# A change to a kernel

A Trainium2 kernel in Tile. Each change is traced through the code before it is run; then its result is given, and at the end why.

## The inputs

From the reference program:

~~~python
D_MODEL = 2048
BATCH = 1
SEQ = 256
DEPTH = 1
SB_HEADS = 16
SB_HEAD_DIM = 128
SB_BLOCK = 128
GDN_HEADS = 16
GDN_K_DIM = 128
GDN_V_DIM = 128
GDN_CONV = 4
GDN_CHUNK = 64
D_FF = -(-8 * D_MODEL // (3 * 256)) * 256
EPS = 1e-6
D_SB = SB_HEADS * SB_HEAD_DIM
D_GDN_K = GDN_HEADS * GDN_K_DIM
D_GDN_V = GDN_HEADS * GDN_V_DIM
D_GDN_QKV = 2 * D_GDN_K + D_GDN_V
IN_SPLITS = (D_SB, D_SB, D_SB, D_GDN_QKV, D_GDN_V, GDN_HEADS, GDN_HEADS, D_MODEL, D_MODEL)
IN_OFFSETS = tuple(int(o) for o in np.cumsum(IN_SPLITS)[:-1])
D_IN = int(sum(IN_SPLITS))
kernel_name = 'hybrid_stickbreak_gdn_adaln_block'
_drawn_inputs = setup_inputs
def setup_inputs(seed: int = 0) -> dict:
    key = jax.random.key(seed)
    ks = jax.random.split(key, 20)
    f32 = jnp.float32
    nrm = lambda k, shape, s: jax.random.normal(k, shape, f32) * s
    gain = lambda k, shape: 1.0 + 0.02 * jax.random.normal(k, shape, f32)
    dt = jnp.exp(jax.random.uniform(ks[10], (DEPTH, GDN_HEADS), f32, np.log(1e-3), np.log(1e-1)))
    return {
        'x': nrm(ks[0], (BATCH, SEQ, D_MODEL), 1.0),
        'c': nrm(ks[1], (BATCH, D_MODEL), 1.0),
        'w_mod': nrm(ks[2], (DEPTH, D_MODEL, 6 * D_MODEL), 0.5 * D_MODEL ** -0.5),
        'b_mod': nrm(ks[3], (DEPTH, 6 * D_MODEL), 0.02),
        'norm1_w': gain(ks[4], (DEPTH, D_MODEL)),
        'w_in': nrm(ks[5], (DEPTH, D_MODEL, D_IN), D_MODEL ** -0.5),
        'q_norm_w': gain(ks[6], (DEPTH, SB_HEAD_DIM)),
        'k_norm_w': gain(ks[7], (DEPTH, SB_HEAD_DIM)),
        'conv_w': nrm(ks[8], (DEPTH, GDN_CONV, D_GDN_QKV), GDN_CONV ** -0.5),
        'a_log': jnp.log(jax.random.uniform(ks[9], (DEPTH, GDN_HEADS), f32, 1.0, 16.0)),
        'dt_bias': dt + jnp.log(-jnp.expm1(-dt)),
        'o_norm_w': gain(ks[11], (DEPTH, GDN_V_DIM)),
        'p_a': nrm(ks[12], (DEPTH, D_SB, D_MODEL), D_SB ** -0.5),
        'p_b': nrm(ks[13], (DEPTH, D_GDN_V, D_MODEL), D_GDN_V ** -0.5),
        'w_out': nrm(ks[14], (DEPTH, D_MODEL, D_MODEL), D_MODEL ** -0.5),
        'norm2_w': gain(ks[15], (DEPTH, D_MODEL)),
        'w_gate': nrm(ks[16], (DEPTH, D_MODEL, D_FF), D_MODEL ** -0.5),
        'w_up': nrm(ks[17], (DEPTH, D_MODEL, D_FF), D_MODEL ** -0.5),
        'w_down': nrm(ks[18], (DEPTH, D_FF, D_MODEL), D_FF ** -0.5),
    }
def setup_inputs(seed=0):
    import zlib
    import numpy as np
    out = dict(_drawn_inputs(seed))
    spreads = {}
    factors = {'b_mod': 2.701,
     'norm1_w': 8.0,
     'q_norm_w': 22.054,
     'k_norm_w': 21.933,
     'a_log': 2.87,
     'o_norm_w': 8.0,
     'norm2_w': 8.0}
    for name, (base, spread) in spreads.items():
        noise = np.random.default_rng([zlib.crc32(name.encode()), seed]).standard_normal(out[name].shape)
        drawn = base * np.exp(spread * noise) if base else spread * noise
        out[name] = __import__('jax').numpy.asarray(drawn.astype(out[name].dtype))
    for name, factor in factors.items():
        out[name] = (out[name] * factor).astype(out[name].dtype)
    return out
~~~

## The kernel

This version passes the check below. Parts that the changes do not touch are left out, as marked.

~~~python
from collections import deque
from contextlib import ExitStack
import numpy as np
import concourse.bass as bass
import concourse.tile as tile
from concourse import mybir
F32 = mybir.dt.float32
F32R = mybir.dt.float32r
AF = mybir.ActivationFunctionType
ALU = mybir.AluOpType
AX = mybir.AxisListType
PSUM = bass.MemoryType.PSUM
P = 128
D = 2048
T = 256
NB = T // P
KT = D // P
H = 16
HG = 4
NG = H // HG
DFF = 5632
EPS = 1e-6
RAWS = 6
PUMP_G2 = 1.4
PUMP_GL = 1.1
PUMP_S = 1.0
PUMP_GA = 1.6
BGF = 120
AHEAD = 2
H2 = 5
F_G = 1
F_BV = 1
ORD = 1
ORD2 = 0
LEVELS = (2, 4, 8, 16, 32)
ISD = float(128 ** -0.5)
OFF_SBQ, OFF_SBK, OFF_SBV = 0, 2048, 4096
OFF_GQ, OFF_GK, OFF_GV = 6144, 8192, 10240
OFF_Z, OFF_BA, OFF_GA, OFF_GB = 12288, 14336, 14368, 16416
def shape_constants():
    r = np.arange(P)[:, None]
    c = np.arange(P)[None, :]
    q = np.arange(64)[None, :]
    cols = [
        (r == c),
        np.ones((P, P)),
        (r <= c),
        (r > c),
        -1.0 * (r > c),
        -np.ones((P, P)),
        (r < c),
        ((r % 2 == 1) & (c == r - 1)),
    ]
    cols += [((r // s) == 2 * (q // s)) for s in LEVELS]
    return np.ascontiguousarray(np.concatenate([np.asarray(m, np.float32) for m in cols], axis=1))
class Job:
    def __init__(self, w, c0, act, done, kt=KT, chan=False, pump=2, hooks=None, before=None, tag="acc", kb=0):
        self.w, self.c0, self.act, self.done = w, c0, act, done
        self.kt, self.chan, self.pump = kt, chan, pump
        self.hooks = hooks or {}
        self.before = before
        self.tag, self.kb = tag, kb
def body(tc, cst, x, c, w_mod, b_mod, norm1_w, w_in, q_norm_w, k_norm_w, conv_w, a_log, dt_bias,
         o_norm_w, p_a, p_b, w_out, norm2_w, w_gate, w_up, w_down, out, dbg=None):
    nc = tc.nc
    ctx = ExitStack()
    x, w_mod, b_mod, w_in, p_a, p_b, w_out, w_gate, w_up, w_down, out, conv_w = (
        t[0] for t in (x, w_mod, b_mod, w_in, p_a, p_b, w_out, w_gate, w_up, w_down, out, conv_w))
    xv = x.rearrange("(b p) d -> p b d", p=P)
    cp = ctx.enter_context(tc.tile_pool(name="cp", bufs=1))
    wp = ctx.enter_context(tc.tile_pool(name="wp", bufs=1))
    big = ctx.enter_context(tc.tile_pool(name="big", bufs=6))
    ps = ctx.enter_context(tc.tile_pool(name="ps", bufs=4, space=PSUM))
    def bank(name, tag="ms"):
        return ps.tile([P, 512], F32, tag=tag, name=name)
    def s16(name, dt=F32):
        return big.tile([P, 16, T], dt, tag="s16", name=name)
    def mm(o, lhsT, rhs, start=True, stop=True):
        nc.tensor.matmul(o, lhsT=lhsT, rhs=rhs, start=start, stop=stop, skip_group_check=True)
    def tt(o, a, b, op):
        nc.vector.tensor_tensor(out=o, in0=a, in1=b, op=op)
    def stt(o, a, s, b, op0, op1, **kw):
        nc.vector.scalar_tensor_tensor(out=o, in0=a, scalar=s, in1=b, op0=op0, op1=op1, **kw)
    def act(o, i, f, **kw):
        nc.scalar.activation(out=o, in_=i, func=f, **kw)
    def f32(t):
        return t.bitcast(F32)
    cs = cp.tile([P, 8 * P + 64 * len(LEVELS)], F32, name="cs")
    nc.sync.dma_start(out=cs, in_=cst)
    ident, ones, triU, triL, negtriL, negones, maskS, m1 = (cs[:, i * P:(i + 1) * P] for i in range(8))
    xmask = [cs[:, 8 * P + 64 * i:8 * P + 64 * (i + 1)] for i in range(len(LEVELS))]
    rmask = cp.tile([P, 4, P], F32R, name="rmask")
    for i, m in enumerate((triU, negtriL, negones, ones)):
        nc.scalar.copy(out=rmask[:, i], in_=m)
    triUr, negtriLr, negonesr, onesr = (rmask[:, i] for i in range(4))
    xm = [m.bitcast(mybir.dt.uint32) for m in xmask]
    def tr(o, i):
        nc.tensor.transpose(o, i, ident)
    rows = cp.tile([P, P], F32, name="rows")
    crow = cp.tile([96, 2, P], F32, name="crow")
# ... lines 101 to 106 left out
    nc.sync.dma_start(out=rows[50:51], in_=o_norm_w)
    act(rows[32:48], rows[32:48], AF.Silu)
    cols = cp.tile([P, 64], F32, name="cols")
    pb = bank("pb_cols")
    tr(pb[:, 0:P], rows)
    nc.vector.tensor_copy(out=cols, in_=pb[:, 0:64])
    n1c, n2c, cc = cols[:, 0:16], cols[:, 16:32], cols[:, 32:48]
    onc = cols[:, 50:51]
    qkw = cp.tile([P, 2], F32, name="qkw")
    nc.vector.tensor_scalar(out=qkw[:, 0:1], in0=cols[:, 48:49], scalar1=ISD, scalar2=None, op0=ALU.mult)
    nc.vector.tensor_copy(out=qkw[:, 1:2], in_=cols[:, 49:50])
    half = cp.tile([P, 16], F32, name="half")
    nc.gpsimd.memset(half, -0.5)
    def rsqrt(o, i):
        nc.gpsimd.tensor_tensor(out=o, in0=i, in1=half[:, 0:o.shape[-1]], op=ALU.pow)
    def mod_steps(i, acc, tag, width, bufs):
# ... lines 123 to 125 left out
        parts = [(k, j) for k in range(KT) for j in range(0, D, width)]
        tiles = {}
        def load(n):
            k, j = parts[n]
            t = wp.tile([P, width], F32, tag=tag, name=f"wm{i}_{n}", bufs=bufs)
            nc.sync.dma_start(out=t, in_=w_mod[k * P:(k + 1) * P, v0 + j:v0 + j + width])
            tiles[n] = t
        load(0)
        for n, (k, j) in enumerate(parts):
            if n + 1 < len(parts):
                load(n + 1)
            t = tiles.pop(n)
            stt(acc[:, j:j + width], t, cc[:, k:k + 1], acc[:, j:j + width], ALU.mult, ALU.add)
            yield
    def mod_cols(acc, o):
        for j in range(2):
            b = bank("pb_mod")
            for i in range(8):
                k = 8 * j + i
                mm(b[:, i * 64:(i + 1) * 64], acc[:, k * P:(k + 1) * P], ones[:, 0:64])
            nc.vector.tensor_copy(out=o[:, 8 * j:8 * j + 8], in_=b[:, 0:512:64])
            yield
    def mod_bcast(acc, o, pool):
        for j in range(4):
            sl = slice(j * 512, (j + 1) * 512)
            hi = pool.tile([P, 512], F32R, tag="c2", name="bch", bufs=4)
            lo = pool.tile([P, 512], F32R, tag="c2", name="bcl", bufs=4)
            nc.scalar.copy(out=hi, in_=acc[:, sl])
            tt(lo, acc[:, sl], f32(hi), ALU.subtract)
            yield
            b = bank("pb_bc")
            mm(b, onesr, hi, True, False)
            mm(b, onesr, lo, False, True)
            nc.scalar.copy(out=o[:, sl], in_=b)
            yield
    chains = deque()
    tph = {}
    credit = [0.0]
    def pump(n):
        credit[0] = min(credit[0] + n, 3.0) if n < 100 else n
        n = int(credit[0])
        credit[0] -= n
        while n > 0 and chains:
            try:
                next(chains[0])
                n -= 1
            except StopIteration:
                chains.popleft()
    def drain():
        while chains:
            pump(1000)
    background = deque()
    def pump_bg(n=1):
        while n > 0 and background and "tp" in tph:
            try:
                next(background[0])
                n -= 1
            except StopIteration:
                background.popleft()
    guard = []
    def order():
        if ORD:
            g = tc.manual_schedule(engines={mybir.EngineType.PE})
            g.__enter__()
            guard.append(g)
    def unorder():
        while guard:
            guard.pop().__exit__(None, None, None)
    def run_jobs(jobs, bg_every=0, outer=(), bg_from=0):
        steps = [(j, q) for group in outer for q in range(group[0].kt // 2) for j in group]
        n_outer = len(steps)
        steps += [(j, q) for j in jobs for q in range(j.kt // 2)]
        ns = len(steps)
        raws, splits = {}, {}
        def load(n):
            j, q = steps[n]
            r = wp.tile([P, 2, 512], F32, tag="raw", name="raw", bufs=RAWS)
            nc.sync.dma_start(out=r, in_=j.w[j.kb * P + q * 256:j.kb * P + (q + 1) * 256, j.c0:j.c0 + 512].rearrange("(k p) n -> p k n", p=P))
            raws[n] = r
        def split(n):
            r = raws.pop(n)
            wh = wp.tile([P, 2, 512], F32R, tag="wh", name="wh", bufs=3)
            wl = wp.tile([P, 2, 512], F32R, tag="wl", name="wl", bufs=3)
            nc.scalar.copy(out=wh, in_=r)
            tt(wl, r, f32(wh), ALU.subtract)
            splits[n] = (wh, wl)
        for n in range(min(RAWS - 1, ns)):
            load(n)
        for n in range(AHEAD):
            split(n)
        tick = 0
        for n, (j, q) in enumerate(steps):
            if n + RAWS - 1 < ns:
                load(n + RAWS - 1)
            if n == n_outer and (outer or ORD2):
                order()
            if n + AHEAD < ns:
                split(n + AHEAD)
            if q == 0:
                if j.before:
                    j.before()
                j.acc = [bank("acc", j.tag) for _ in range(2)]
            wh, wl = splits.pop(n)
            acc = j.acc
            for kk in range(2):
                k = q * 2 + kk
                if k in j.hooks:
                    j.hooks[k]()
                ah, al = j.act()
                ka = j.kb + k
                first, last = k == 0, k == j.kt - 1
                if j.chan:
                    for cb in range(4):
                        o = acc[cb // 2][:, (cb % 2) * T:(cb % 2 + 1) * T]
                        s = slice(cb * P, (cb + 1) * P)
                        mm(o, wh[:, kk, s], ah[:, ka], first and cb % 2 == 0, False)
                        mm(o, wh[:, kk, s], al[:, ka], False, False)
                        mm(o, wl[:, kk, s], ah[:, ka], False, last)
                else:
                    for b in range(NB):
                        s = slice(b * P, (b + 1) * P)
                        mm(acc[b], ah[:, ka, s], wh[:, kk], first, False)
                        mm(acc[b], al[:, ka, s], wh[:, kk], False, False)
                        mm(acc[b], ah[:, ka, s], wl[:, kk], False, last)
                if n < n_outer and sums:
                    next(sums[0], None)
                    if tick % 3 == 0:
                        next(sums[0], None)
                pump(j.pump)
                tick += 1
                if bg_every and tick >= bg_from and tick % bg_every == 0:
                    pump_bg()
            if q == j.kt // 2 - 1:
                j.done(acc)
    tps_cm = tc.tile_pool(name="tps", bufs=1, reuse_waits="tile")
    tps = tps_cm.__enter__()
    acc01 = big.tile([P, 2, D], F32, tag="s16", name="acc01")
    accb = big.tile([P, 2, D], F32, tag="s16", name="accb")
    nc.gpsimd.memset(acc01, 0.0)
    nc.sync.dma_start(out=acc01[0:1, 0], in_=b_mod[D:2 * D].rearrange("(o d) -> o d", o=1))
    nc.sync.dma_start(out=acc01[0:1, 1], in_=b_mod[0:D].rearrange("(o d) -> o d", o=1))
    mcols = cp.tile([P, 4, KT], F32, name="mcols")
    pieces = ((0, 4), (4, 4), (8, 4), (12, 2), (14, 2))
    def u_sums(pi):
        k0, kn = pieces[pi]
        c0, cn = k0 * P, kn * P
        kg = 4 // kn
        for g in range(KT // kg):
            t = tps.tile([P, 2, kg, cn], F32, tag="smod", name="smod", bufs=9)
            for n, v0 in enumerate((D, 0)):
                nc.gpsimd.dma_start(out=t[:, n], in_=w_mod[g * kg * P:(g + 1) * kg * P, v0 + c0:v0 + c0 + cn]
                                    .rearrange("(k p) n -> p k n", p=P))
            for kk in range(kg):
                k = kg * g + kk
                a = (acc01, accb)[k % 2][:, :, c0:c0 + cn]
                if k == 1:
                    nc.vector.tensor_scalar(out=a, in0=t[:, :, kk], scalar1=cc[:, k:k + 1], scalar2=None, op0=ALU.mult)
                else:
                    stt(a, t[:, :, kk], cc[:, k:k + 1], a, ALU.mult, ALU.add)
            yield
        kr = slice(k0, k0 + kn)
        pm = bank("pb_mod")
        for n in range(2):
            for i in range(kn):
                o = pm[:, 64 * (4 * n + i):64 * (4 * n + i + 1)]
                mm(o, acc01[:, n, c0 + i * P:c0 + (i + 1) * P], ones[:, 0:64], True, False)
                mm(o, accb[:, n, c0 + i * P:c0 + (i + 1) * P], ones[:, 0:64], False, True)
        stt(mcols[:, 0, kr], pm[:, 0:64 * kn:64], 1.0, n1c[:, kr], ALU.add, ALU.mult)
# ... lines 294 to 298 left out
    xs = big.tile([P, NB, D], F32, tag="s16", name="xs")
    nc.sync.dma_start(out=xs, in_=xv)
    wba = tps.tile([P, KT, 32], F32, name="wba")
    nc.sync.dma_start(out=wba, in_=w_in[:, OFF_BA:OFF_BA + 32].rearrange("(k p) n -> p k n", p=P))
    for i in range(2):
        nc.sync.dma_start(out=crow[:, i], in_=conv_w.rearrange("a (k p) -> (a k) p", p=P)[i * 96:(i + 1) * 96])
    adt = cp.tile([P, 2, H], F32, name="adt")
    nc.sync.dma_start(out=adt[:, 0], in_=a_log.partition_broadcast(P))
    nc.sync.dma_start(out=adt[:, 1], in_=dt_bias.partition_broadcast(P))
    cw = cp.tile([P, 2, 96], F32, name="cw")
# ... lines 309 to 313 left out
    ss = cp.tile([P, 4, 8], F32, name="ss")
# ... lines 315 to 318 left out
    rstd1 = cp.tile([P, 2], F32, name="rstd1")
# ... lines 320 to 329 left out
    wbah = tps.tile([P, KT, 32], F32R, name="wbah")
    wbal = tps.tile([P, KT, 32], F32R, name="wbal")
    nc.scalar.copy(out=wbah, in_=wba)
    tt(wbal, wba, f32(wbah), ALU.subtract)
    uh, ul = s16("uh", F32R), s16("ul", F32R)
    uact = lambda: (uh, ul)
    pba = []
    def u_piece(pi):
# ... lines 338 to 340 left out
        if pi + 1 < len(pieces):
            sums.append(u_sums(pi + 1))
        for k in range(k0, k0 + kn, 2):
            for i in range(2):
# ... lines 345 to 348 left out
            tt(ul[:, k2], xT[:, k2], f32(uh[:, k2]), ALU.subtract)
        if not pba:
            pba.append(bank("pb_ba"))
        o = pba[0][0:32, 0:T]
        for k in range(k0, k0 + kn):
# ... lines 354 to 356 left out
    beta = cp.tile([P, NB, H], F32, name="beta")
    gt = cp.tile([P, NB, H], F32, name="gt")
    gth = cp.tile([P, NB, H], F32R, name="gth")
    gtl = cp.tile([P, NB, H], F32R, name="gtl")
    egc = cp.tile([P, NB, H], F32, name="egc")
    edec = cp.tile([P, H], F32, name="edec")
    def gdn_scalars():
        baT = cp.tile([32, T], F32, name="baT")
# ... lines 365 to 368 left out
        ba = cp.tile([P, NB, 32], F32, name="ba")
        nc.vector.tensor_copy(out=ba, in_=pt[:, 0:64].rearrange("p (b n) -> p b n", b=NB))
        gs = cp.tile([P, 4, NB, H], F32, name="gs")
        ea = cp.tile([P, H], F32, name="ea")
# ... lines 373 to 391 left out
    def bc(v, n=P):
        return v.unsqueeze(2).to_broadcast([P, v.shape[1], n])
    def mid(v, n):
        return v.unsqueeze(1).to_broadcast([P, n, v.shape[1]])
    def four(b):
        return b.rearrange("p (h n) -> p h n", h=4)
    def conv_done(dst, blk, part=None):
        def done(acc):
            if part is not None:
                for i in range(2):
                    tt(part[:, i], acc[i], part[:, i], ALU.add)
                acc = [part[:, i] for i in range(2)]
            for cb in range(4):
                ch = blk * 4 + cb
                src = acc[cb // 2][:, (cb % 2) * T:(cb % 2 + 1) * T]
                d = dst[:, cb]
                w = lambda tap: cwv[:, tap * 48 + ch:tap * 48 + ch + 1]
                act(d, src, AF.Copy, scale=w(3))
                for tap in (2, 1, 0):
                    s = 3 - tap
                    stt(d[:, s:], src[:, :T - s], w(tap), d[:, s:], ALU.mult, ALU.add)
            act(dst, dst, AF.Silu)
        return done
    GDN_ORDER = ("K0 D0 K1 KK0 D1 T0 V0 X0 KK1 Q0 T1 X0 V1 Q0 A0 X0 X1 Q0 Q1 B0 X0 X1 A1 Q0 Q1 B1 X0 X1 . Q0 Q1 . "
                 "Y0 X1 . W0 Q1 . U0 X1 . S0 Q1 . S1 Y1 O0 . W1 R1 . U1 . . O1 . E1").split()
    def gdn_chain(g, qT, kT, vT):
        hs = slice(g * HG, (g + 1) * HG)
        wA, wB = (big.tile([P, 4, 1024], F32, tag="s16", name=f"gw{i}") for i in range(2))
        sysv = lambda t: t.rearrange("p (s n) -> p s n", n=P)
        bv, L, Dm, attT = (sysv(wA[:, i]) for i in range(4))
        U, Tm = (sysv(wB[:, i]) for i in range(2))
        tp = tph["tp"]
        obp = tph["obp"]
        X = wB[:, 2, 0:512].rearrange("p (s n) -> p s n", n=64)
        u0 = four(wB[:, 2, 512:1024])
        u0e = four(wB[:, 3, 0:512])
        k0 = four(wB[:, 3, 512:1024])
        rr = tp.tile([P, 2, 16], F32, tag="rr", name="rr", bufs=2)
        r = rr[:, 1]
        rq, rk = r[:, 0:8], r[:, 8:16]
        co = tp.tile([P, 3, 8], F32, tag="co", name="co", bufs=2)
        brk, nbrk2, bge = co[:, 0], co[:, 1], co[:, 2, 0:4]
        sso = tp.tile([P, 4, 8], F32, tag="sso", name="sso", bufs=2)
        flat = lambda t: t.rearrange("p s n -> p (s n)")
        h2 = lambda n, dt=F32: four(tp.tile([P, 512], dt, tag="h2", name=n, bufs=H2))
        level = [0, 0]
# ... lines 438 to 440 left out
        def gates(c):
            Gh, Gl = h2("Gh", F32R), h2("Gl", F32R)
            for h in range(HG):
                hh = g * HG + h
                if F_G:
                    act(Gh[:, h], triL, AF.Copy, scale=f32(gth)[:, c, hh:hh + 1])
                    act(Gl[:, h], triL, AF.Copy, scale=f32(gtl)[:, c, hh:hh + 1])
            if not F_G:
                tt(Gh, mid(triL, HG), bc(f32(gth)[:, c, hs]), ALU.mult)
                tt(Gl, mid(triL, HG), bc(f32(gtl)[:, c, hs]), ALU.mult)
            hold["G", c] = Gh, Gl
        def step(op, c):
# ... lines 453 to 455 left out
            lo4 = slice(c * 256, (c + 1) * 256)
            ph = lambda b, h: b[:, h * P:(h + 1) * P]
            if op in "KT":
                src, n0 = (kT, 8) if op == "K" else (qT, 0)
                b = bank("pb_" + op)
                for h in range(HG):
                    tr(ph(b, h), src[:, h, ts])
                if op == "K" and c == 0:
                    nc.scalar.copy(out=k0, in_=four(b))
                j = h2("sqj")
                for h in range(HG):
                    n = n0 + c * HG + h
# ... lines 468 to 484 left out
            elif op == "V":
# ... lines 486 to 488 left out
                if F_BV:
                    for h in range(HG):
                        act(bv[:, c * HG + h], ph(b, h), AF.Copy, scale=brk[:, c * HG + h:c * HG + h + 1])
                else:
                    tt(bv[:, s4], four(b), bc(brk[:, s4]), ALU.mult)
            elif op == "KK":
# ... lines 495 to 516 left out
            elif op in "XQ":
# ... lines 518 to 521 left out
                if op == "X":
                    for h, y in enumerate(sys):
                        mm(b[:, h * 64:(h + 1) * 64].rearrange("p (b s) -> p b s", s=s), L[:, y], odd[:, h])
                    nc.scalar.copy(out=X[:, s4], in_=b.rearrange("p (y n) -> p y n", n=64))
                else:
                    for h, y in enumerate(sys):
                        mm(b[:, h * 64:(h + 1) * 64], Tm[:, y], X[:, y])
# ... lines 529 to 554 left out
            elif (op, c) == ("S", 0):
                b = bank("pb_s")
                for h in range(HG):
                    mm(ph(b, h), k0[:, h], u0e[:, h])
                hold["S"] = S = h2("S")
                nc.scalar.copy(out=S, in_=four(b))
            elif (op, c) == ("O", 0):
                b = bank("pb_o0")
                for h in range(HG):
                    mm(ph(b, h), attT[:, h], u0[:, h])
                j = h2("sqj")
                for h in range(HG):
                    act(j[:, h], ph(b, h), AF.Square, accum_out=sso[:, 0, h:h + 1])
                nc.scalar.copy(out=obp[:, 0, g * 512:(g + 1) * 512], in_=b)
            elif (op, c) == ("S", 1):
                b = bank("pb_ks")
                for h in range(HG):
                    mm(ph(b, h), kT[:, h, P:], hold["S"][:, h])
                t1 = h2("t1")
                tt(t1, four(b), bc(bge), ALU.mult)
                tt(bv[:, HG:], bv[:, HG:], t1, ALU.add)
            elif op == "R":
                b = bank("pb_qs")
                for h in range(HG):
                    mm(ph(b, h), qT[:, h, P:], hold["S"][:, h])
                hold["o"] = o1 = h2("o1")
                tt(o1, four(b), bc(egc[:, 1, hs]), ALU.mult)
            elif (op, c) == ("U", 1):
                b = bank("pb_u1")
                for h in range(HG):
                    mm(ph(b, h), U[:, HG + h], bv[:, HG + h])
                hold["u1"] = u1 = h2("u1")
                nc.scalar.copy(out=u1, in_=four(b))
            elif (op, c) == ("O", 1):
# ... lines 589 to 592 left out
                tt(o1, four(b), o1, ALU.add)
                j = h2("sqj")
                for h in range(HG):
                    act(j[:, h], o1[:, h], AF.Square, accum_out=sso[:, 0, HG + h:HG + h + 1])
            elif op == "E":
# ... lines 598 to 602 left out
                stt(sso[:, 3], sso[:, 2], ISD, rq, ALU.mult, ALU.mult)
                dst0, dst1 = (obp[:, i, g * 512:(g + 1) * 512] for i in range(2))
                o1 = hold["o"]
                for h in range(HG):
                    sl = slice(h * P, (h + 1) * P)
                    act(dst0[:, sl], dst0[:, sl], AF.Copy, scale=sso[:, 3, h:h + 1])
                    act(dst1[:, sl], o1[:, h], AF.Copy, scale=sso[:, 3, HG + h:HG + h + 1])
            else:
                raise ValueError(op)
        gates(0)
# ... lines 613 to 618 left out
    def open_phase():
        tps_cm.__exit__(None, None, None)
        tph["cm"] = tc.tile_pool(name="tpa", bufs=1, reuse_waits="tile")
        tph["tp"] = tph["cm"].__enter__()
        tph["obp"] = big.tile([P, NB, D], F32, tag="s16", name="obp")
        gdn_scalars()
    part = []
    def park(i):
        def done(acc):
            if not part:
                part.append(big.tile([P, 4, 2, 512], F32, tag="s16", name="part"))
            for n in range(2):
                nc.scalar.copy(out=part[0][:, i, n], in_=acc[n])
        return done
    jobs = []
    outer = ([], [])
    for g in range(NG):
        tl = {}
        def begin(tl=tl):
            if "tp" not in tph:
                return
            while len(chains) > 1:
                pump(1)
            for i, n in enumerate("qkv"):
                tl[n] = tph["tp"].tile([P, HG, T], F32, tag=f"t4{i}", name=f"g{n}", bufs=2)
        for i, n in enumerate("qkv"):
            def done(acc, tl=tl, n=n, i=i, g=g, begin=begin):
                if g == 0 and n == "q":
                    open_phase()
                    begin()
                conv_done(tl[n], i * 4 + g, part[0][:, i] if g == 1 else None)(acc)
                if n == "v":
                    chains.append(gdn_chain(g, tl["q"], tl["k"], tl["v"]))
            c0 = (OFF_GQ, OFF_GK, OFF_GV)[i] + g * 512
            tag = "ms" if n == "v" else "acc"
            piece_hook = lambda lo, hi: {k0: (lambda pi=pi: u_piece(pi)) for pi, (k0, _) in enumerate(pieces)
                                         if n == "q" and lo <= k0 < hi}
            bf = begin if i == 0 else None
            if g == 0:
                outer[1].append(Job(w_in, c0, uact, done, chan=True, pump=0, before=bf, tag=tag, hooks=piece_hook(8, 16)))
            elif g == 1:
                outer[0].append(Job(w_in, c0, uact, park(i), kt=8, chan=True, pump=0, tag=tag, hooks=piece_hook(0, 8)))
                jobs.append(Job(w_in, c0, uact, done, kt=8, kb=8, chan=True, pump=PUMP_G2, before=bf))
            else:
                jobs.append(Job(w_in, c0, uact, done, chan=True, pump=PUMP_G2 if g == 2 else PUMP_GL, before=bf))
    oa = {}
    def sb_chain(g, qs, ks, vs):
        if g == 0:
            oa["h"], oa["l"] = s16("oah", F32R), s16("oal", F32R)
            tc.keep_in_program_order(nc.scalar.preload_act_table_set("natural_log_exp_and_others"))
        tp = tph["tp"]
        w = big.tile([P, 4, 1024], F32, tag="s16", name="sbw")
        qT, kT = (w[:, i].rearrange("p (h t) -> p h t", h=HG) for i in range(2))
        rest = w[:, 2:4].rearrange("p a b -> p (a b)")
        s8 = tp.tile([P, 2, 16], F32, tag="rr", name="s8", bufs=2)
        h2 = lambda n, dt=F32: tp.tile([P, 512], dt, tag="h2", name=n, bufs=H2)
        for i, t in enumerate((qs, ks)):
            for b in range(NB):
                j = h2("sqj")
                for h in range(HG):
                    n = i * 8 + b * HG + h
# ... lines 680 to 684 left out
        def scale(i, b):
            t = (qs, ks)[i]
            n = i * 8 + b * HG
            tt(four(t[:, b]), four(t[:, b]), bc(s8[:, 1, n:n + HG]), ALU.mult)
# ... lines 689 to 703 left out
        def logits(h):
# ... lines 705 to 709 left out
            SP = rest[:, par * W3:(par + 1) * W3]
            ls = rest[:, (2 + par) * W3:(3 + par) * W3]
            a = h2("a")[:, 0:W3]
            act(a, zz, AF.Abs)
            act(a, a, AF.Exp, scale=-1.0)
            act(a, a, AF.Ln, bias=1.0)
            stt(SP, zz, 0.0, a, ALU.max, ALU.add)
            dsp = SP.rearrange("p (b t) -> p b t", b=3)[:, 0:3:2, :]
            tt(dsp, dsp, mid(maskS, 2), ALU.mult)
            stt(ls, zz, 0.0, a, ALU.min, ALU.subtract)
            SPh = h2("SPh", F32R)[:, 0:W3]
            SPl = h2("SPl", F32R)[:, 0:W3]
            nc.scalar.copy(out=SPh, in_=SP)
            tt(SPl, SP, f32(SPh), ALU.subtract)
            hold["s", h] = SPh, SPl, ls
        def after(h):
            SPh, SPl, ls = hold.pop(("s", h))
            pa_ = bank("pb_af")
            mm(pa_[:, 0:W3], negtriLr, SPh, True, False)
            mm(pa_[:, 0:W3], negtriLr, SPl, False, False)
            mm(pa_[:, P:T], negonesr, SPh[:, T:W3], False, False)
            mm(pa_[:, P:T], negonesr, SPl[:, T:W3], False, True)
            wt = h2("wt")[:, 0:W3]
            tt(wt, pa_[:, 0:W3], ls, ALU.add)
            act(wt, wt, AF.Exp)
            dw = wt.rearrange("p (b t) -> p b t", b=3)[:, 0:3:2, :]
            tt(dw, dw, mid(maskS, 2), ALU.mult)
            hold["w", h] = wt
        def values(h):
            wt = hold.pop(("w", h))
            po = bank("pb_oa")
            hc = slice(h * P, (h + 1) * P)
            mm(po[:, 0:T], vs[:, 0, hc], wt[:, 0:T], True, False)
            mm(po[:, P:T], vs[:, 1, hc], wt[:, T:W3], False, True)
            hh = g * HG + h
            nc.scalar.copy(out=oa["h"][:, hh], in_=po[:, 0:T])
            tt(oa["l"][:, hh], po[:, 0:T], f32(oa["h"][:, hh]), ALU.subtract)
        for n in range(HG + 1):
            for f, h, gap in ((logits, n, 3), (values, n - 1, 2), (after, n, 2)):
                if 0 <= h < HG:
                    f(h)
                    for _ in range(gap):
                        yield
    for g in range(NG):
        tl = {}
        def begin(tl=tl):
            while len(chains) > 1:
                pump(1)
            for i, n in enumerate("qkv"):
                tl[n] = tph["tp"].tile([P, NB, 512], F32, tag=f"t4{i}", name=f"s{n}", bufs=2)
        for i, n in enumerate("qkv"):
            def done(acc, tl=tl, n=n, g=g):
                for b in range(NB):
                    nc.scalar.copy(out=tl[n][:, b], in_=acc[b])
                if n == "v":
                    chains.append(sb_chain(g, tl["q"], tl["k"], tl["v"]))
            jobs.append(Job(w_in, (OFF_SBQ, OFF_SBK, OFF_SBV)[i] + g * 512, uact, done, pump=PUMP_S if g else PUMP_GL,
                            before=begin if i == 0 else None))
    def mod_col_task(i, slot):
        acc = tph["tp"].tile([P, D], F32, tag="macc", name="macc", bufs=1)
        yield from mod_steps(i, acc, "mraw", 1024, 2)
        yield from mod_cols(acc, mcols[:, slot])
    background.append(mod_col_task(3, 3))
    background.append(mod_col_task(4, 2))
    st = {}
    def ga_begin():
        st["ga"] = big.tile([P, NB, D], F32, tag="s16", name="ga")
    def ga_done(n):
        def done(acc):
            for b in range(NB):
                act(st["ga"][:, b, n * 512:(n + 1) * 512], acc[b], AF.Sigmoid)
        return done
    for n in range(4):
        jobs.append(Job(w_in, OFF_GA + n * 512, uact, ga_done(n), pump=PUMP_GA, before=ga_begin if n == 0 else None,
                        hooks={14: drain} if n == 1 else None))
    run_jobs(jobs, bg_every=4, outer=outer, bg_from=BGF)
    drain()
    pump_bg(1000)
    unorder()
    tph["cm"].__exit__(None, None, None)
    tpc = tc.tile_pool(name="tpc", bufs=1, reuse_waits="tile")
    tq = tpc.__enter__()
    jobs = []
    def pa_done(n):
        def done(acc):
            for b in range(NB):
                d = st["ga"][:, b, n * 512:(n + 1) * 512]
                tt(d, acc[b], d, ALU.mult)
        return done
    for n in range(4):
        jobs.append(Job(p_a, n * 512, lambda: (oa["h"], oa["l"]), pa_done(n)))
    def split_out(o_h, o_l, pt, k0, b, scale=None):
        oh = o_h[:, k0:k0 + 4, b * P:(b + 1) * P]
        ol = o_l[:, k0:k0 + 4, b * P:(b + 1) * P]
        if scale is None:
            nc.scalar.copy(out=oh, in_=four(pt))
            tt(ol, four(pt), f32(oh), ALU.subtract)
        else:
            act(oh, four(pt), AF.Copy, scale=scale)
            stt(ol, four(pt), scale, f32(oh), ALU.mult, ALU.subtract)
    def transpose_chain(src, o_h, o_l, k0, scale=None):
        for b in range(NB):
            pt = bank("pb_tr")
            for i in range(4):
                tr(pt[:, i * P:(i + 1) * P], src(b)[:, i * P:(i + 1) * P])
            yield
            split_out(o_h, o_l, pt, k0, b, scale)
            yield
    def z_begin():
        st["obh"], st["obl"] = s16("obh", F32R), s16("obl", F32R)
    def z_done(n):
        def done(acc):
            for b in range(NB):
                zs = tq.tile([P, 512], F32, tag="c2", name="zs", bufs=4)
                act(zs, acc[b], AF.Silu)
                d = tph["obp"][:, b, n * 512:(n + 1) * 512]
                tt(d, d, zs, ALU.mult)
            chains.append(transpose_chain(lambda b: tph["obp"][:, b, n * 512:(n + 1) * 512], st["obh"], st["obl"], n * 4, onc))
        return done
    for n in range(4):
        jobs.append(Job(w_in, OFF_Z + n * 512, uact, z_done(n), pump=1, before=z_begin if n == 0 else None))
    def gb_begin():
        st["gb"] = big.tile([P, NB, D], F32, tag="s16", name="gb")
    def gb_done(n):
        def done(acc):
            for b in range(NB):
                act(st["gb"][:, b, n * 512:(n + 1) * 512], acc[b], AF.Sigmoid)
        return done
    for n in range(4):
        jobs.append(Job(w_in, OFF_GB + n * 512, uact, gb_done(n), pump=1, before=gb_begin if n == 0 else None))
    def pb_begin():
        drain()
        st["mh"], st["ml"] = s16("mh", F32R), s16("ml", F32R)
    def pb_done(n):
        def done(acc):
            for b in range(NB):
                d = st["gb"][:, b, n * 512:(n + 1) * 512]
                tt(d, acc[b], d, ALU.mult)
                tt(d, d, st["ga"][:, b, n * 512:(n + 1) * 512], ALU.add)
            chains.append(transpose_chain(lambda b: st["gb"][:, b, n * 512:(n + 1) * 512], st["mh"], st["ml"], n * 4))
        return done
    for n in range(4):
        jobs.append(Job(p_b, n * 512, lambda: (st["obh"], st["obl"]), pb_done(n), pump=1,
                        before=pb_begin if n == 0 else None))
    def gate_task(i, key):
        acc = tq.tile([P, D], F32, tag="macc2", name="macc2", bufs=1)
        yield from mod_steps(i, acc, "mraw", 1024, 2)
        st[key] = tq.tile([P, D], F32, tag="gbc", name=key, bufs=1)
        yield from mod_bcast(acc, st[key], tq)
    background.append(gate_task(2, "g1"))
    def wo_begin():
        st["h"] = big.tile([P, NB, D], F32, tag="s16", name="h")
        nc.sync.dma_start(out=st["h"], in_=xv)
        pump_bg(1000)
    def wo_done(n):
        def done(acc):
            for b in range(NB):
                sl = slice(n * 512, (n + 1) * 512)
                t = tq.tile([P, 512], F32, tag="c2", name="wt2", bufs=4)
                tt(t, acc[b], st["g1"][:, sl], ALU.mult)
                hd = st["h"][:, b, sl]
                tt(hd, hd, t, ALU.add)
                act(t, hd, AF.Square, accum_out=ss[:, 2, b * 4 + n:b * 4 + n + 1])
        return done
    for n in range(4):
        jobs.append(Job(w_out, n * 512, lambda: (st["mh"], st["ml"]), wo_done(n), pump=1,
                        before=wo_begin if n == 0 else None, hooks={12: drain} if n == 0 else None))
    def ffn_begin():
        r2 = cp.tile([P, 4], F32, name="r2")
        nc.vector.tensor_reduce(out=r2[:, 0:2], in_=ss[:, 2].rearrange("p (b n) -> p b n", b=2), axis=AX.X, op=ALU.add)
        nc.vector.tensor_scalar(out=r2[:, 2:4], in0=r2[:, 0:2], scalar1=1.0 / D, scalar2=EPS, op0=ALU.mult, op1=ALU.add)
        rstd2 = cp.tile([P, 2], F32, name="rstd2")
        rsqrt(rstd2, r2[:, 2:4])
        nc.vector.tensor_scalar(out=mcols[:, 2], in0=mcols[:, 2], scalar1=1.0, scalar2=None, op0=ALU.add)
        tt(mcols[:, 2], mcols[:, 2], n2c, ALU.mult)
        hn = big.tile([P, NB, D], F32, tag="s16", name="hn")
        for b in range(NB):
            nc.vector.tensor_scalar(out=hn[:, b], in0=st["h"][:, b], scalar1=rstd2[:, b:b + 1], scalar2=None, op0=ALU.mult)
        st["u2h"], st["u2l"] = s16("u2h", F32R), s16("u2l", F32R)
        one = cp.tile([P, 2], F32, name="one")
        nc.gpsimd.memset(one, 1.0)
        norm_apply(hn, mcols[:, 2], mcols[:, 3], st["u2h"], st["u2l"])
        background.append(gate_task(5, "g2"))
    def norm_apply(src, A, B, oh, ol):
        for j in range(KT // 2):
# ... lines 895 to 899 left out
            uf = tq.tile([P, 2, T], F32, tag="c2", name="uf2", bufs=4)
            for i in range(2):
                k = 2 * j + i
                if i == 0:
                    act(uf[:, i], pt[:, i * T:(i + 1) * T], AF.Identity, scale=A[:, k:k + 1], bias=B[:, k:k + 1])
                else:
                    nc.vector.tensor_scalar(out=uf[:, i], in0=pt[:, i * T:(i + 1) * T], scalar1=A[:, k:k + 1],
                                            scalar2=B[:, k:k + 1], op0=ALU.mult, op1=ALU.add)
            nc.scalar.copy(out=oh[:, 2 * j:2 * j + 2], in_=uf)
            tt(ol[:, 2 * j:2 * j + 2], uf, f32(oh[:, 2 * j:2 * j + 2]), ALU.subtract)
    u2act = lambda: (st["u2h"], st["u2l"])
    for part, (f0, nf) in enumerate(((0, 6), (6, 5))):
        def half_begin(part=part):
            if part == 0:
                ffn_begin()
            fb = [big.tile([P, 4, 1024], F32R, tag="s16", name=f"ff{i}") for i in range(3)]
            st["fb"] = fb
        class FF:
            def __init__(self, fb, lo):
                self.fb, self.lo = fb, lo
            def at(self, k):
                n, i = divmod(k, 8)
                return self.fb[n], i
            def __getitem__(self, key):
                _, k, s = key
                j = self.lo * 24 + (k.start if isinstance(k, slice) else k)
                n, i = divmod(j, 16)
                v = self.fb[n].rearrange("p a b -> p (a b)").rearrange("p (k t) -> p k t", t=T)
                if isinstance(k, slice):
                    return v[:, i:i + 4, s]
                return v[:, i, s]
        def g_done(f):
            def done(acc):
                st["sg"] = []
                for b in range(NB):
                    t = tq.tile([P, 512], F32, tag="sg", name="sg", bufs=4)
                    act(t, acc[b], AF.Silu)
                    st["sg"].append(t)
            return done
        def up_done(f):
            def done(acc):
                sg = st["sg"]
                for b in range(NB):
                    tt(sg[b], acc[b], sg[b], ALU.mult)
                fh, fl = FF(st["fb"], 0), FF(st["fb"], 1)
                chains.append(transpose_chain(lambda b: sg[b], fh, fl, f * 4))
            return done
        for f in range(nf):
            c0 = (f0 + f) * 512
            jobs.append(Job(w_gate, c0, u2act, g_done(f), pump=1, before=half_begin if f == 0 else None))
            jobs.append(Job(w_up, c0, u2act, up_done(f), pump=1))
        def dn_begin(part=part):
            if part == 0:
                pump_bg(1000)
        def dn_done(n, part):
            def done(acc):
                sl = slice(n * 512, (n + 1) * 512)
                for b in range(NB):
                    t = tq.tile([P, 512], F32, tag="c2", name="dt", bufs=4)
                    tt(t, acc[b], st["g2"][:, sl], ALU.mult)
                    hd = st["h"][:, b, sl]
                    tt(hd, hd, t, ALU.add)
                    if part:
                        nc.sync.dma_start(out=out[b * P:(b + 1) * P, sl], in_=hd)
            return done
        for n in range(4):
            jobs.append(Job(w_down[f0 * 512:(f0 + nf) * 512], n * 512,
                            lambda: (FF(st["fb"], 0), FF(st["fb"], 1)), dn_done(n, part), kt=nf * 4, pump=1,
                            before=dn_begin if n == 0 else None, hooks={nf * 4 - 4: drain} if n == 0 else None))
    run_jobs(jobs, bg_every=6)
    drain()
    pump_bg(1000)
    unorder()
    tpc.__exit__(None, None, None)
    ctx.close()
_INS = ['x', 'c', 'w_mod', 'b_mod', 'norm1_w', 'w_in', 'q_norm_w', 'k_norm_w', 'conv_w', 'a_log', 'dt_bias',
        'o_norm_w', 'p_a', 'p_b', 'w_out', 'norm2_w', 'w_gate', 'w_up', 'w_down']
def kernel(**inputs):
# ... lines 978 to 982 left out
    for name, a in feed:
        arrays[f"in_{name}"] = a
        args.append(nc.dram_tensor(f"in_{name}", a.shape, mybir.dt.from_np(a.dtype), kind="ExternalInput").ap())
    o = nc.dram_tensor("out_0", (1, T, D), F32, kind="ExternalOutput").ap()
    with tile.TileContext(nc) as tc:
        body(tc, *args, o)
    r = _run(nc, [arrays], core_ids=[0])
    return r.results[0]["out_0"]
~~~

## The check

Each version is built for the chip and then run in the instruction-level simulator with its race detector on. The run must end, and the outputs must be finite and agree with the reference within bounds. A version can fail by a data race, a semaphore race, a deadlock, NaN or inf, wrong values, a read of memory that it has not written, or a refusal by the build. The simulator fills memory that was never written with NaN and refuses most reads of bytes that still belong to an earlier tile. Tile gives a tile its slot at its first write; tiles of one tag take their slots in the order in which the code first writes them, while other ready work may be reordered; a deadlock over slots is found when the kernel is built.

## Change 1, to the kernel above

~~~diff
--- before.py
+++ after.py
@@ -30,7 +30,8 @@
 H2 = 5
 F_G = 1
 F_BV = 1
-ORD = 1
+ORD = ("PE","Activation","DVE")
+MID = 1
 ORD2 = 0
 LEVELS = (2, 4, 8, 16, 32)
 ISD = float(128 ** -0.5)
@@ -185,7 +186,7 @@
     guard = []
     def order():
         if ORD:
-            g = tc.manual_schedule(engines={mybir.EngineType.PE})
+            g = tc.manual_schedule(engines={getattr(mybir.EngineType, e) for e in ORD})
             g.__enter__()
             guard.append(g)
     def unorder():
@@ -219,7 +220,7 @@
                 load(n + RAWS - 1)
             if n == n_outer and (outer or ORD2):
                 order()
-            if n + AHEAD < ns:
+            if not MID and n + AHEAD < ns:
                 split(n + AHEAD)
             if q == 0:
                 if j.before:
@@ -228,6 +229,8 @@
             wh, wl = splits.pop(n)
             acc = j.acc
             for kk in range(2):
+                if MID and kk and n + AHEAD < ns:
+                    split(n + AHEAD)
                 k = q * 2 + kk
                 if k in j.hooks:
                     j.hooks[k]()
~~~

### Trace

1. The hunks:
 - `ORD` goes from `1` to `("PE","Activation","DVE")`, and `MID = 1` is new.
 - `order()` builds its engine set from the three names.
 - The early `split(n + AHEAD)` is switched off by `not MID`.
 - The same split now sits at `kk == 1`, before the hooks. It touches tags `raw` (6 slots), `wh` and `wl` (3 each), with ACT and DVE writing.

2. Could the moved split lose a tile?
 - Splits 0 and 1 precede the loop. Trip 0 pops 0 and makes 2 at `kk=1`; trip 1 pops 1 and makes 3; trip n pops n, made in trip n-2.
 - At the end, `n + AHEAD < ns` stops at ns-1, so each index is made once.
 - `raws[n+2]` comes from `load(n+5)` of trip n-3, or from the first five loads. Every pop finds its key.

3. Can `wh`'s three slots block under program order?
 - Split n+2 needs the slot of n-1, whose matmuls were all written in trip n-1.
 - `load(n+5)` needs raw n-1, read by split n-1 in trip n-3.
 - Both releases are earlier in program order, so this closes.

4. Where does the new ordering apply?
 - `if n == n_outer and (outer or ORD2): order()` fires once, in the first `run_jobs`, after the outer groups. It ends at `unorder()` after `drain()`.
 - The second `run_jobs` has `outer=()` and `ORD2=0`, so it is not ordered.
 - Inside the window, an ACT or DVE instruction waiting for a slot holds back everything written after it on that engine. Before, only PE was held so.

5. So does any tile's first write in the window come before the last access of the tile whose slot it needs?
 - `t4`: `begin` pumps until one chain is left, so chain g-2 is over before g's tiles. Closed.
 - `acc`: 4 banks, two per job, read in `done` before the second next job. Closed.
 - `macc`: the two background tasks run one after the other. Closed.
 - `h2` in the printed attention steps: `a`, `SPh`, `SPl` and the previous `wt` make four of five, and `SPh` and `SPl` die in `after`. Closed for the printed lines.

6. Tag `s16` has `bufs=6`.
 - At the GDN stage: `uh`, `ul`, `obp`, `part`, `gw0`, `gw1` are six. Chains run one at a time through `chains[0]`, so the next pair of `gw` follows the last use of the former.
 - At the attention stage: `uh`, `ul`, `obp`, `oah`, `oal` and one `sbw` are six again. `part` is gone after job group 1.
 - `uh` and `ul` still feed the ga, z and gb jobs. `obp` is read in `z_done`, and `oah`/`oal` by the `p_a` jobs. None frees early.

7. Next comes `st["ga"] = big.tile(...)`, a seventh tile, first written by `act(st["ga"]...AF.Sigmoid)` in `ga_done(0)` on ACT. Its only possible slot is the last `sbw`. Has chain 3 finished with `sbw` by then?
 - Chain 3 is appended at the `done` of the last attention v job, so its pumping starts with ga job 0. That job pumps 16 times 1.6, or 25.6, plus a carried fraction below 1: at most 26 advances, all before `ga_done(0)`.
 - The printed loop yields 5 for n=0, then 7 for each of n=1 and n=2: 19. For n=3, `logits` gives 3 and `values` 2: 24. `after(3)`, which reads `ls` inside `sbw`, is advance 25 with no yield before the loop.
 - Before the loop stand the q/k squares, scaling and transposes. Part of `sb_chain` is left out there, so its yields cannot be counted; two or more put `after(3)` past the budget.
 - The code's own `hooks={14: drain} if n == 1` sits in ga job 1 and finishes whatever is left, later than `ga_done(0)`.

8. What happens if chain 3 is unfinished?
 - The Sigmoid into `ga` waits on ACT for the `sbw` slot. The remaining chain work, such as `act(a, zz, AF.Abs)`, `nc.scalar.copy(out=SPh, in_=SP)` and `act(wt, wt, AF.Exp)`, follows it on ACT.
 - `sbw` is released only after `tt(wt, pa_[:, 0:W3], ls, ALU.add)`, which needs `SPh` through PE. The Sigmoid waits for the chain and the chain waits behind the Sigmoid.
 - With PE alone ordered, ACT could run the chain's ready work first; that freedom is now gone.

9. Remaining places: the new operands and shapes are the old ones, so no engine rule or value changes. The Trainium skill's PSUM page forbids two engines in one bank and quadrant at once; Tile's tracking still covers that, as no dependency was removed.

10. Weighing: the split move closes by the index count. The ordering of ACT brings a slot cycle between `ga` and the last `sbw`, subject only to at least two unseen yields in the prelude, which is very likely given the work there. The forecast is a deadlock over `s16` slots, found when the kernel is built.

Verdict before the run: it deadlocks (chance of passing: 10 in 100).

### Result

The version deadlocked.

~~~text
DeadlockException: Deadlock detected!
Tile wm2_2_8769 (needed by I-8770, InstDMACopy from kernel.py::132) is waiting for a slot of tag 'mraw' of pool 'wp' (bufs=2); all of that tag's slots are held by wm2_0_8710, wm2_1_8712.
Tile raw_8244 (needed by I-8245, InstDMACopy from kernel.py::204) is waiting for a slot of tag 'raw' (without tag= or offset=, a tile's tag is its name) of pool 'wp' (bufs=6); all of that tag's slots are held by raw_8057, raw_8089, raw_8112, raw_8155, raw_8180, raw_8221.
Tile ga_7881 (needed by I-8153, InstActivation from kernel.py::86) is waiting for a slot of tag 's16' of pool 'big' (bufs=6); all of that tag's slots are held by oah_5915, oal_5916, obp_1678, sbw_7890, uh_209, ul_210.
If the tiles on a line above must be live at the same time, raise bufs= for their tag or give some of them another tag.
  line 990, in kernel: with tile.TileContext(nc) as tc:
~~~

## Trying a fix

Steps 7 and 8 found this fault. `ga_7881`, first written by I-8153, waits for tag `s16`, whose six slots include `sbw_7890`, the last chain's tile. One repair is to finish that chain before `ga_done(0)` writes; ga job 1 drains too late.

~~~diff
--- before.py
+++ after.py
@@ -785,5 +785,5 @@
     for n in range(4):
         jobs.append(Job(w_in, OFF_GA + n * 512, uact, ga_done(n), pump=PUMP_GA, before=ga_begin if n == 0 else None,
-                        hooks={14: drain} if n == 1 else None))
+                        hooks={14: drain} if n == 0 else None))
     run_jobs(jobs, bg_every=4, outer=outer, bg_from=BGF)
     drain()
~~~

The hook now runs in ga job 0 at k = 14, so every access to the last `sbw` is written before the first Sigmoid into `ga`. The six `s16` slots then suffice. The drained chain takes `ms` banks and `h2` tiles in the order that earlier chains used, while the job keeps its `acc` banks. The message names no earlier tile as waiting, which favours the rest of the window. A later fault may still be hidden. Chance of passing: 87 in 100.

The patched version passed the check.

The run confirms that finishing the chain in ga job 0 removes the slot cycle; it did not time the version, and nothing ran on a chip. The patch cures the fault and leaves all of change 1 in place. It moves one hook, so what is left of chain 3 is written in one burst near the end of ga job 0 and can no longer be interleaved, as the code writes it, with ga job 1's matmuls.

## Why change 1 failed

The check text gives the rule: a tile gets its slot at its first write. That write waits until every access to the outgoing tile is done, and on an engine held in program order everything written after it waits too. The build deadlocks if an access to the outgoing tile, or work that such an access depends on, is held behind that write, directly or through another held engine. Writing the last access before the first write of the incoming tile rules this out.

Before change 1 only PE was held in order, so ACT could run the chain's ready work ahead of the Sigmoid. The `drain` in ga job 1 came early enough for PE: it stands before ga job 2, the first job that needs the `acc` banks read by `ga_done(0)`.

On a chip. The build stops while the instructions are being ordered, so no program exists and nothing reaches a chip.

The trace in hindsight. The forecast was right, and steps 7 and 8 decided it. Step 7 rested on the left-out prelude of `sb_chain` for at least two yields. Step 10 takes two as enough for the cycle, and that is too few: with exactly two, `after(3)` is written no later than the first pump of ga job 1, before that job's first `split`, and its matmuls and `tt` need nothing that ACT keeps behind the Sigmoid. The wait of step 8 needs more unseen yields, so that chain work on ACT, or DVE work behind a `split` that waits for ACT, stands in between; the printed lines do not give their number. The result fits that: `sbw_7890` is still held when `ga_7881` waits, and its higher number fits a chain first advanced after `ga_begin`.

Step 5 closed `h2` for the printed lines only; the message lists no wait on that tag, and the patched version passed with `H2 = 5`. Step 6's six holders match the message.

To carry over. When a change makes a further engine keep program order, check for each full tag whether the last access to the outgoing tile is written before the first write of the incoming one. If it is not, check that no access to the outgoing tile, nor anything such an access depends on, is held behind that write, directly or through another held engine. A drain placed after that write is too late when the drained work is held in this way, even if it sufficed with only PE ordered.
